# A change to a kernel

A Trainium2 kernel in Tile for eight cores. Each change is traced through the code before it is run; then its result is given, and at the end why.

## The inputs

From the reference program:

~~~python
D_MODEL = 1024
BATCH = 1
SEQ = 512
DEPTH = 2
CHUNK = 64
Q_BLOCK = 128
P_DIM = 256
MLA_HEADS = 8
MLA_NOPE = 64
MLA_ROPE = 32
MLA_V = 64
Q_LORA = 256
KV_LORA = 256
ROPE_BASE = 10000.0
SB_HEADS = 8
SB_DIM = 64
FOX_HEADS = 16
FOX_DIM = 64
D_FF = ((-(-8 * D_MODEL // 3)) + 255) // 256 * 256
DEEPNORM_ALPHA = (2.0 * DEPTH) ** 0.25
DEEPNORM_BETA = (8.0 * DEPTH) ** -0.25
N_EVEN = (DEPTH + 1) // 2
N_ODD = DEPTH // 2
IN_A = Q_LORA + KV_LORA + MLA_ROPE
IN_B = 3 * SB_HEADS * SB_DIM
IN_C = 3 * FOX_HEADS * FOX_DIM + FOX_HEADS
MIX_A = MLA_HEADS * MLA_V + SB_HEADS * SB_DIM
MIX_C = FOX_HEADS * FOX_DIM
kernel_name = "hybrid_mla_stickbreak_fox_deepnorm"
_drawn_inputs = setup_float32
def setup_float32(seed: int = 0) -> dict:
    key = jax.random.key(0)
    ks = iter(jax.random.split(key, 32))
    def dense(shape, fan_in, scale=1.0):
        return jax.random.normal(next(ks), shape, jnp.float32) * (fan_in ** -0.5) * scale
    def gain(shape):
        return 1.0 + 0.02 * jax.random.normal(next(ks), shape, jnp.float32)
    def bias(shape):
        return 0.02 * jax.random.normal(next(ks), shape, jnp.float32)
    return {
        "x": jax.random.normal(next(ks), (BATCH, SEQ, D_MODEL), jnp.float32),
        "p": jax.random.normal(next(ks), (DEPTH, BATCH, SEQ, P_DIM), jnp.float32),
        "a_w_in": dense((N_EVEN, D_MODEL, IN_A + IN_B), D_MODEL),
        "a_q_norm": gain((N_EVEN, Q_LORA)),
        "a_w_uq": dense((N_EVEN, Q_LORA, MLA_HEADS * (MLA_NOPE + MLA_ROPE)), Q_LORA),
        "a_kv_norm": gain((N_EVEN, KV_LORA)),
        "a_w_ukv": dense((N_EVEN, KV_LORA, MLA_HEADS * (MLA_NOPE + MLA_V)), KV_LORA),
        "a_w_out": dense((N_EVEN, MIX_A, D_MODEL), MIX_A, DEEPNORM_BETA),
        "c_w_in": dense((N_ODD, D_MODEL, IN_C), D_MODEL),
        "c_b_f": jax.random.uniform(next(ks), (N_ODD, FOX_HEADS), jnp.float32, 1.0, 4.0),
        "c_w_out": dense((N_ODD, MIX_C, D_MODEL), MIX_C, DEEPNORM_BETA),
        "ffn_w1": dense((DEPTH, D_MODEL, D_FF), D_MODEL),
        "ffn_w3": dense((DEPTH, D_MODEL, D_FF), D_MODEL),
        "ffn_w2": dense((DEPTH, D_FF, D_MODEL), D_FF, DEEPNORM_BETA),
        "ln1_g": gain((DEPTH, D_MODEL)),
        "ln1_b": bias((DEPTH, D_MODEL)),
        "ln2_g": gain((DEPTH, D_MODEL)),
        "ln2_b": bias((DEPTH, D_MODEL)),
        "ple_w_proj": dense((DEPTH, P_DIM, D_MODEL), P_DIM),
        "ple_w_gate": dense((DEPTH, D_MODEL, D_MODEL), D_MODEL),
        "ple_b_gate": bias((DEPTH, D_MODEL)),
    }
def setup_float32(seed=0):
    import zlib
    import numpy as np
    out = dict(_drawn_inputs(seed))
    spreads = {}
    factors = {'a_q_norm': 8.0, 'a_kv_norm': 8.0, 'ple_b_gate': 8.0}
    for name, (base, spread) in spreads.items():
        noise = np.random.default_rng([zlib.crc32(name.encode()), seed]).standard_normal(out[name].shape)
        drawn = base * np.exp(spread * noise) if base else spread * noise
        out[name] = __import__('jax').numpy.asarray(drawn.astype(out[name].dtype))
    for name, factor in factors.items():
        out[name] = (out[name] * factor).astype(out[name].dtype)
    return out
def setup_inputs():
    return {k: jnp.asarray(v).astype(jnp.bfloat16) for k, v in setup_float32(0).items()}
~~~

## The kernel

This version passes the check below.

~~~python
import numpy as np
from concourse import mybir
import concourse.bass as bass
from concourse.kernels.custom_comms.mesh import tile_mesh_allgather_device, tile_mesh_alltoall_device
BF = mybir.dt.bfloat16
F32 = mybir.dt.float32
FP = mybir.dt.float16
AF = mybir.ActivationFunctionType
ALU = mybir.AluOpType
AX = mybir.AxisListType
SYNC = mybir.DependencyInfo(mybir.DependencyClass.Sync, mybir.DependencyReason.DATA)
RG = [list(range(8))]
ALL = ("core_a", "core_b", "hbm")
ALPHA = float(4.0 ** 0.25)
NEG = -1.0e30
def input_shard_spec():
    return {
        "a_w_uq": (None, None, ALL),
        "a_w_ukv": (None, None, ALL),
        "ffn_w1": (None, None, ALL),
        "ffn_w3": (None, None, ALL),
        "ffn_w2": (None, ALL, None),
    }
def _tables():
    i = np.arange(128)
    p, f = i[:, None], i[None, :]
    t = {}
    t["ident"] = (p == f).astype(np.float32)
    t["negtri"] = -(p >= f).astype(np.float32)
    t["negones"] = -np.ones((128, 128), np.float32)
    t["m_mla"] = np.where(f // 64 <= p // 64, 0.0, NEG).astype(np.float32)
    t["m_cau"] = np.where(f <= p, 0.0, NEG).astype(np.float32)
    t["m_sbT"] = np.where(p < f, 0.0, NEG).astype(np.float32)
    t["m_01"] = (p < f).astype(np.float32)
    e4 = np.zeros((128, 128), np.float32)
    for g in range(4):
        e4[g, g * 32:(g + 1) * 32] = 1.0
    t["e4"] = e4
    for h in range(2):
        s = np.zeros((128, 128), np.float32)
        s[h, :] = 1.0
        s[2 + h, :] = 1.0
        t["sel%d" % h] = s
    import ml_dtypes
    hi = float(np.float32(ALPHA).astype(ml_dtypes.bfloat16))
    t["ah"] = t["ident"] * hi
    t["al"] = t["ident"] * (ALPHA - hi)
    t["tri"] = (p <= f).astype(np.float32)
    t["gm"] = (p % 32 == f % 32).astype(np.float32) * 0.25
    msc = np.zeros((128, 128), np.float32)
    msc[2:4, 0] = -1.0
    msc[:, 1] = -0.5
    t["misc"] = msc
    bfc = np.concatenate([t[k] for k in BNAMES], axis=1)
    inv = 1.0 / (10000.0 ** (np.arange(0, 32, 2, dtype=np.float32) / 32))
    ang = np.arange(512, dtype=np.float32)[:, None] * inv[None, :].astype(np.float32)
    c, s = np.cos(ang), np.sin(ang)
    krt = np.concatenate([c, c, -s, s], axis=1).astype(np.float32)
    qrt = np.concatenate([c, c, s, s], axis=1).T
    return bfc, krt, np.ascontiguousarray(qrt).astype(np.float32)
BNAMES = ["ident", "negtri", "negones", "m_mla", "m_cau", "m_sbT", "m_01", "e4", "sel0", "sel1", "ah", "al", "tri", "gm", "misc"]
class PEW:
    def __init__(self, eng):
        self.eng, self.t = eng, 0.0
    def _cost(self, o, rhs, mul):
        n = 1
        for d in o.shape[1:]:
            n *= d
        c = max(n / 2400.0, 0.027) + 0.002
        if rhs.dtype == F32:
            c *= 4
        self.t += c * mul
    def matmul(self, o, l, r, **kw):
        m = o.shape[0]
        self._cost(o, r, m / 128.0 if m in (32, 64) else 1.0)
        return self.eng.matmul(o, l, r, **kw)
    def transpose(self, o, i, ident):
        self._cost(o, i, 1.0)
        return self.eng.transpose(o, i, ident)
class Proc:
    def __init__(self, gen, ready=0.0, parent=None, rank=0):
        self.gen, self.ready, self.parent, self.kids, self.rank = gen, ready, parent, 0, rank
def run_procs(pe, procs, idle):
    live = list(procs)
    while live:
        p = min(live, key=lambda q: (max(q.ready, pe.t), q.ready, q.rank))
        if p.ready > pe.t:
            idle(p.ready - pe.t)
            pe.t = max(pe.t, p.ready)
        try:
            y = next(p.gen)
        except StopIteration:
            live.remove(p)
            if p.parent is not None:
                p.parent.kids -= 1
                p.parent.ready = max(p.parent.ready, pe.t)
                if p.parent.kids == 0:
                    live.append(p.parent)
            continue
        if isinstance(y, list):
            live.remove(p)
            p.kids, p.ready = len(y), pe.t
            live.extend(Proc(g, pe.t, p, p.rank + j * 0.01) for j, g in enumerate(y))
        elif isinstance(y, tuple):
            p.ready = max(pe.t, y[1])
        else:
            p.ready = pe.t + y
def kernel(tc, ins, outs):
    nc = tc.nc
    out = outs[0]
    pe, act, dve, pool = PEW(nc.tensor), nc.scalar, nc.vector, nc.gpsimd
    bfc, krt, qrt = _tables()
    import ml_dtypes
    d_id = nc.inline_tensor(np.ascontiguousarray(bfc[:, 0:128]).astype(ml_dtypes.bfloat16), name="c_id")
    d_bfc = nc.inline_tensor(np.ascontiguousarray(bfc[:, 128:]).astype(ml_dtypes.bfloat16), name="c_bf")
    d_krt = nc.inline_tensor(krt, name="c_krt")
    d_qrt = nc.inline_tensor(qrt, name="c_qrt")
    pid = nc.partition_id()
    with tc.sbuf_pool(name="sb", bufs=1) as sb, tc.psum_pool(name="ps", bufs=1) as ps:
        def T(shape, dt, name, tag=None, bufs=1):
            return sb.tile(shape, dt, name=name, tag=tag or name, bufs=bufs)
        EV = {}
        def PT(name, tag="S", shape=(128, 512), dt=F32):
            return ps.tile(list(shape), dt, name=name, tag=tag, bufs={"S": 3, "T": 2, "A": 2, "D": 1}[tag])
        def after(d, ev):
            if ev is not None:
                tc.add_manual_dep(d.ins, ev.ins.name, SYNC, reason="paced load")
        def ld(o, i, ev=None):
            d = nc.sync.dma_start(out=o, in_=i)
            after(d, ev)
            return d
        ci = T([128, 128], BF, "ci")
        cb = T([128, 128 * (len(BNAMES) - 1)], BF, "cb")
        C = {n: cb[:, (i - 1) * 128:i * 128] for i, n in enumerate(BNAMES)}
        C["ident"] = ci[:]
        idh = T([128, 128], FP, "idh")
        krs = T([64, 64], F32, "krs")
        qrs = T([128, 512], F32, "qrs")
        x_own = T([64, 1024], BF, "x_own")
        xin = ins["x"][0]
        act.dma_start(out=ci[:], in_=d_id[:, :])
        for h in range(2):
            ld(x_own[h * 32:(h + 1) * 32, :], xin[bass.ds(pid * 32 + h * 256, 32), :])
        wc = T([128, 8, 544], BF, "wc")
        wcv = ins["a_w_in"][0][:, 0:544].rearrange("(k p) n -> p k n", p=128)
        ld(wc[:, 0:4, :], wcv[:, 0:4, :])
        for h in range(2):
            act.dma_start(out=krs[h * 32:(h + 1) * 32, :], in_=d_krt[bass.ds(pid * 32 + h * 256, 32), :])
        ld(wc[:, 4:8, :], wcv[:, 4:8, :])
        xoT = T([128, 8, 64], BF, "xoT")
        xsend = T([128, 2, 8, 32], BF, "xsend")
        xall0 = [T([128, 8, 8, 32], BF, "xin%d" % h, tag="xall%d" % h) for h in range(2)]
        wout, gate, proj, w1, w3, w2 = {}, {}, {}, {}, {}, {}
        vec4 = T([4, 5, 2, 256], BF, "vec4")
        p_own = T([128, 256], BF, "p_own")
        wfx = T([128, 8, 386], BF, "wfx")
        bfb = T([1, 130], BF, "bfb")
        onesrow = T([1, 128], BF, "onesrow")
        nhalf = T([128, 1], F32, "nhalf")
        nmask = T([128, 1], F32, "nmask")
        tri = T([128, 128], F32, "tri")
        ones32 = T([128, 128], F32, "ones32")
        gmat = T([128, 128], F32, "gmat")
        aid = T([128, 128], F32, "aid")
        pool.memset(nhalf[:], -0.5)
        eps = T([1, 1], F32, "eps")
        pool.memset(eps[:], 1e-5)
        pool.memset(bfb[:, 0:128], 0.0)
        pool.memset(onesrow[:], 1.0)
        pool.memset(ones32[:], 1.0)
        def p_wout(l):
            wout[l] = t = T([128, 8, 1024], BF, "wout%d" % l, tag="wout")
            if l == 0:
                v = ins["a_w_out"][0].rearrange("(j r p) n -> j p r n", j=2, p=64)
                return [(t[j * 64:(j + 1) * 64, q * 4:q * 4 + 4, :], v[j][:, q * 4:q * 4 + 4, :]) for q in range(2) for j in range(2)]
            v = ins["c_w_out"][0].rearrange("(k p) n -> p k n", p=128)
            return [(t[:, q:q + 2, :], v[:, q:q + 2, :]) for q in range(0, 8, 2)]
        def p_big(dst, key, name, src, tag, nk=8, step=2):
            dst[key] = t = T([128, nk, 1024], BF, name, tag=tag)
            v = src.rearrange("(k p) n -> p k n", p=128)
            return [(t[:, q:q + step, :], v[:, q:q + step, :]) for q in range(0, nk, step)]
        def p_w13(l):
            r = []
            for d, n in ((w1, "w1"), (w3, "w3")):
                d[l] = t = T([128, 8, 352], BF, "%s_%d" % (n, l), tag=n)
                v = ins["ffn_" + n][l].rearrange("(k p) n -> p k n", p=128)
                r += [(t[:, q * 4:q * 4 + 4, :], v[:, q * 4:q * 4 + 4, :]) for q in range(2)]
            return r
        def p_w2(l):
            w2[l] = c = T([128, 3, 1024], BF, "w2_%d" % l, tag="w2")
            return [(c[:, 0:2, :], ins["ffn_w2"][l][0:256, :].rearrange("(k p) n -> p k n", p=128)),
                    (c[0:96, 2, :], ins["ffn_w2"][l][256:352, :])]
        def p_vec():
            return [(vec4[:, j, :, :], ins[n].rearrange("l (g f) -> g l f", g=4))
                    for j, n in enumerate(["ln1_g", "ln1_b", "ln2_g", "ln2_b", "ple_b_gate"])]
        def p_own_rows():
            return [(p_own[(l * 2 + h) * 32:(l * 2 + h + 1) * 32, :], ins["p"][l, 0, bass.ds(pid * 32 + h * 256, 32), :])
                    for l in range(2) for h in range(2)]
        def p_wfx():
            cw = ins["c_w_in"][0]
            r = [(wfx[:, :, j * 128:(j + 1) * 128], cw[:, bass.ds(pid * 128 + 1024 * j, 128)].rearrange("(k p) n -> p k n", p=128)) for j in range(3)]
            r.append((wfx[:, :, 384:386], cw[:, bass.ds(pid * 2 + 3072, 2)].rearrange("(k p) n -> p k n", p=128)))
            r.append((bfb[:, 128:130], ins["c_b_f"][0:1, bass.ds(pid * 2, 2)]))
            return r
        def fetch(ev, *lists):
            for l in lists:
                for o, i in l:
                    ld(o, i, ev)
        pool.tensor_copy(idh[:], C["ident"])
        pool.tensor_scalar(out=aid[:], in0=C["ident"], scalar1=ALPHA, scalar2=None, op0=ALU.mult)
        uqs = T([128, 2, 128], FP, "uqs")
        ukvs = T([128, 2, 128], FP, "ukvs")
        gqf = T([128, 2, 2], F32, "gqf")
        def prep_small():
            dve.tensor_copy(gqf[:], gq[:])
            for f in range(2):
                dve.tensor_scalar(out=uqs[:, f, 0:96], in0=uq[:, f, :], scalar1=gqf[:, 0, f:f + 1], scalar2=float(96.0 ** -0.5), op0=ALU.mult, op1=ALU.mult)
                dve.tensor_scalar(out=uqs[:, f, 96:112], in0=uqs[:, f, 80:96], scalar1=-1.0, scalar2=None, op0=ALU.mult)
                dve.tensor_copy(uqs[:, f, 112:128], uqs[:, f, 64:80])
                dve.tensor_scalar(out=ukvs[:, f, :], in0=ukv[:, f, :], scalar1=gqf[:, 1, f:f + 1], scalar2=None, op0=ALU.mult)
            dve.tensor_copy(tri[:], C["tri"])
            dve.tensor_copy(gmat[:], C["gm"])
            dve.tensor_copy(nmask[:], C["misc"][:, 0:1])
        EXG = {}
        cTa = T([128, 8, 320], FP, "cTa")
        wsb = T([128, 8, 3, 64], BF, "wsb")
        uq = T([128, 2, 96], BF, "uq")
        ukv = T([128, 2, 128], BF, "ukv")
        gq = T([128, 2, 2], BF, "gq")
        def proc_c():
            yield ("at", 13.0)
            tp = PT("tp_xo", "T", (128, 1024), BF)
            for k in range(8):
                pe.transpose(tp[:, k * 64:(k + 1) * 64], x_own[:, k * 128:(k + 1) * 128], C["ident"][0:64, 0:64])
            EV["xs"] = dve.tensor_copy(xsend[:].rearrange("p h k t -> p k h t"), tp[:, 0:512].rearrange("p (k h t) -> p k h t", k=8, h=2))
            dve.tensor_copy(xoT[:].rearrange("p k t -> p (k t)"), tp[:, 0:512])
            for h in range(2):
                tile_mesh_allgather_device(tc, xall0[h][:].rearrange("p r k t -> p r (k t)"), xsend[:, h].rearrange("p k t -> p (k t)"),
                                           "R p f -> S p R f", replica_groups=RG, stream="AB"[h])
            for j in range(3):
                ld(wsb[:, :, j, :], ins["a_w_in"][0][:, bass.ds(pid * 64 + 544 + 512 * j, 64)].rearrange("(k p) n -> p k n", p=128), EV["xs"])
            ld(cb[:], d_bfc[:, :], EV["xs"])
            ld(gq[:, 0, :], ins["a_q_norm"][0].rearrange("(f p) -> p f", p=128), EV["xs"])
            ld(gq[:, 1, :], ins["a_kv_norm"][0].rearrange("(f p) -> p f", p=128), EV["xs"])
            ld(uq[:], ins["a_w_uq"][0].rearrange("(f p) n -> p f n", p=128), EV["xs"])
            ld(ukv[:], ins["a_w_ukv"][0].rearrange("(f p) n -> p f n", p=128), EV["xs"])
            yield ("at", 15.0)
            cps = PT("cps", "A")
            kps_ = PT("krps", "A")
            for q in range(2):
                for k in range(q * 4, q * 4 + 4):
                    st, sp_ = (k == 0), (k == 7)
                    pe.matmul(cps[0:64, 0:256], xoT[:, k, :], wc[:, k, 0:256], start=st, stop=sp_, skip_group_check=True)
                    pe.matmul(cps[64:128, 0:256], xoT[:, k, :], wc[:, k, 256:512], start=st, stop=sp_, skip_group_check=True)
                for k in range(q * 4, q * 4 + 4):
                    pe.matmul(kps_[0:64, 0:32], xoT[:, k, :], wc[:, k, 512:544], start=(k == 0), stop=(k == 7))
                if q == 0:
                    yield ("at", 16.6)
            junk = T([128, 256], BF, "junk", bufs=2)
            ss = T([128, 1], F32, "ss")
            act.activation(junk[:], cps[:, 0:256], AF.Square, scale=1.0 / 16, accum_out=ss[:])
            msq = T([128, 1], F32, "msq")
            dve.tensor_scalar(out=msq[:], in0=ss[:], scalar1=1e-6, scalar2=None, op0=ALU.add)
            rr = T([128, 1], F32, "rr")
            pool.tensor_tensor(out=rr[:], in0=msq[:], in1=nhalf[:], op=ALU.pow)
            krt_ = T([64, 128], FP, "krtile")
            pool.memset(krt_[:, 0:64], 0.0)
            ka = T([64, 32], F32, "ka")
            kb_ = T([64, 32], F32, "kb_")
            dve.tensor_tensor(out=ka[:], in0=kps_[0:64, 0:32], in1=krs[:, 0:32], op=ALU.mult)
            dve.tensor_tensor(out=kb_[:, 0:16], in0=kps_[0:64, 16:32], in1=krs[:, 32:48], op=ALU.mult)
            dve.tensor_tensor(out=kb_[:, 16:32], in0=kps_[0:64, 0:16], in1=krs[:, 48:64], op=ALU.mult)
            dve.tensor_tensor(out=krt_[:, 64:96], in0=ka[:], in1=kb_[:], op=ALU.add)
            dve.tensor_tensor(out=krt_[:, 96:128], in0=ka[:], in1=kb_[:], op=ALU.add)
            cn = T([128, 256], FP, "cn")
            dve.tensor_scalar(out=cn[:], in0=cps[:, 0:256], scalar1=rr[:, 0:1], scalar2=None, op0=ALU.mult)
            yield 2.5
            tp = PT("tp_c", "T", (128, 1024), FP)
            for f in range(2):
                pe.transpose(tp[:, f * 128:(f + 1) * 128], cn[:, f * 128:(f + 1) * 128], idh[:])
            pe.transpose(tp[:, 256:320], krt_[:], idh[0:64, 0:64])
            cT = T([128, 320], FP, "cT")
            ev_c = dve.tensor_copy(cT[:], tp[:, 0:320])
            tile_mesh_allgather_device(tc, cTa[:], cT[:], "R p f -> S p R f", replica_groups=RG, stream="C")
            EXG["c"] = pe.t + 4.8
            prep_small()
            fetch(ev_c, [(qrs[64:128, :], d_qrt[:, :])], p_wout(0), p_vec(), p_w13(0))
            yield ("at", 30.0)
            prep_vectors()
        qTs, kTs = T([64, 512], BF, "qTs"), T([64, 512], BF, "kTs")
        vs = T([128, 4, 64], BF, "vs")
        qTm, kTm = T([128, 512], FP, "qTm"), T([128, 512], FP, "kTm")
        vm = T([128, 4, 64], FP, "vm")
        qTf, kTf = T([128, 512], BF, "qTf"), T([128, 512], BF, "kTf")
        vf = T([128, 4, 128], BF, "vf")
        sp4 = T([128, 4, 4], F32, "sp4")
        spc = T([128, 3, 4], F32, "spc")
        a4 = T([4, 512], BF, "a4")
        sbsp = {}
        infl = []
        vb = T([128, 5, 2, 256], F32, "vb")
        def prep_vectors():
            for j in range(4):
                t = PT("vps%d" % j, "A")
                pe.matmul(t[:], C["e4"][0:4, :], vec4[:, j].rearrange("p l f -> p (l f)"), start=True, stop=True)
                (act.copy if j % 2 else dve.tensor_copy)(vb[:, j].rearrange("p l f -> p (l f)"), t[:])
        pT = T([128, 2, 128], BF, "pT")
        phalf = {}
        def prep_p():
            yield ("at", 56.0)
            tp = PT("tp_p", "T", (128, 1024), BF)
            for f in range(2):
                pe.transpose(tp[:, f * 128:(f + 1) * 128], p_own[:, f * 128:(f + 1) * 128], C["ident"])
            dve.tensor_copy(pT[:].rearrange("p f t -> p (f t)"), tp[:, 0:256])
            for l in range(2):
                for h in range(2):
                    t = PT("pp%d%d" % (l, h), "A")
                    i = l * 2 + h
                    for f in range(2):
                        for g in range(4):
                            pe.matmul(t[g * 32:(g + 1) * 32, 0:256], pT[:, f, i * 32:(i + 1) * 32], proj[l][:, f, g * 256:(g + 1) * 256],
                                      start=(f == 0), stop=(f == 1), tile_position=(0, g * 32), skip_group_check=True)
                    d = T([128, 256], F32, "ph%d%d" % (l, h))
                    act.activation(d[:], t[:, 0:256], AF.Copy, scale=0.5)
                    phalf[l, h] = d
        def sb_qkv(h):
            hs = slice(h * 256, (h + 1) * 256)
            xa = xall0[h]
            yield ("at", 20.5 if h == 0 else 22.0)
            qk = PT("sbqk", "S")
            for k in range(8):
                pe.matmul(qk[:, 0:256].rearrange("p (r t) -> p r t", r=8), wsb[:, k, 0:2, :].rearrange("p j n -> p (j n)"), xa[:, :, k, :], start=(k == 0), stop=(k == 7))
            act.activation(qTs[:, hs], qk[0:64, 0:256], AF.Copy, scale=0.125)
            dve.tensor_copy(kTs[:, hs], qk[64:128, 0:256])
            yield 0
            v = PT("sbv", "S")
            for b in range(2):
                for k in range(8):
                    for r in range(4):
                        pe.matmul(v[r * 32:(r + 1) * 32, b * 64:(b + 1) * 64], xa[:, b * 4 + r, k, :], wsb[:, k, 2, :],
                                  start=(k == 0 and b == 0), stop=(k == 7), tile_position=(0, r * 32), skip_group_check=True)
            dve.tensor_copy(vs[:, h * 2:h * 2 + 2, :].rearrange("p b n -> p (b n)"), v[:, 0:128])
        def sb_softplus(h):
            yield 0.5
            Z = {}
            nkb = h * 2 + 2
            for pr in range(nkb // 2):
                z = PT("sbz%d" % pr, "SSA"[h + pr])
                for j in range(2):
                    kb = pr * 2 + j
                    c0 = 128 if kb == h * 2 + 1 else 0
                    Z[kb] = (z, j * 256, c0)
                    pe.matmul(z[:, j * 256 + c0:(j + 1) * 256], kTs[:, kb * 128:(kb + 1) * 128], qTs[:, h * 256 + c0:(h + 1) * 256],
                              start=(j == 0), stop=False, skip_group_check=True)
            sp = T([128, nkb, 256], BF, "sbsp%d" % h)
            for kb in range(nkb):
                z, o, c0 = Z[kb]
                act.activation(sp[:, kb, c0:256], z[:, o + c0:o + 256], AF.Softplus)
                if kb >= h * 2:
                    dve.tensor_tensor(out=sp[:, kb, c0:c0 + 128], in0=sp[:, kb, c0:c0 + 128], in1=C["m_01"], op=ALU.mult)
            sbsp[h] = (sp, Z, nkb)
            yield (2.8 if h == 0 else 2.0)
        def sb_exp(h):
            sp, Z, nkb = sbsp[h]
            A = T([128, nkb, 256], BF, "sba%d" % h)
            for kb in range(nkb - 1, -1, -1):
                z, o, c0 = Z[kb]
                if kb >= h * 2:
                    pe.matmul(z[:, o + c0:o + c0 + 128], C["ident"], C["m_sbT"], start=False, stop=False, skip_group_check=True)
                for k2 in range(nkb - 1, kb, -1):
                    c2 = Z[k2][2]
                    pe.matmul(z[:, o + c2:o + 256], C["negones"], sp[:, k2, c2:256], start=False, stop=False, skip_group_check=True)
                pe.matmul(z[:, o + c0:o + 256], C["negtri"], sp[:, kb, c0:256], start=False, stop=True, skip_group_check=True)
            for z, o, n in ([(Z[0][0], 0, 2)] if h == 0 else [(Z[2][0], 2, 2), (Z[0][0], 0, 2)]):
                if o == h * 2:
                    act.activation(A[:, o, :], z[:, 0:256], AF.Exp)
                    act.activation(A[:, o + 1, 128:256], z[:, 384:512], AF.Exp)
                else:
                    act.activation(A[:, o:o + 2, :].rearrange("p k t -> p (k t)"), z[:, 0:512], AF.Exp)
            sbsp[h] = (A, Z, nkb)
            yield 0
        def sb_pv(h, O):
            A, Z, nkb = sbsp[h]
            for kb in range(nkb):
                c0 = Z[kb][2]
                pe.matmul(O[64:128, c0:256], vs[:, kb, :], A[:, kb, c0:256], start=(kb == 0), stop=(kb == nkb - 1), skip_group_check=True)
        def mla_qkv(h):
            hs = slice(h * 256, (h + 1) * 256)
            def cr(f, j):
                o = f * 128 + j * 64 + h * 32
                return cTa[:, :, o:o + 32]
            yield ("at", EXG["c"])
            qp = PT("mq", "S")
            for f in range(2):
                pe.matmul(qp[:, 0:256].rearrange("p (r t) -> p r t", r=8), uqs[:, f, :], cr(f, 0), start=(f == 0), stop=(f == 1))
            act.copy(qTm[0:64, hs], qp[0:64, 0:256])
            dve.tensor_tensor(out=qTm[64:128, hs], in0=qp[64:128, 0:256], in1=qrs[64:128, hs], op=ALU.mult)
            kp = PT("mk", "S")
            for f in range(2):
                pe.matmul(kp[0:64, 0:256].rearrange("p (r t) -> p r t", r=8), ukvs[:, f, 0:64], cr(f, 1), start=(f == 0), stop=(f == 1))
            act.copy(kTm[0:64, hs], kp[0:64, 0:256])
            pool.tensor_copy(kTm[64:128, hs].rearrange("p (r t) -> p r t", r=8), cTa[64:128, :, 256 + h * 32:256 + h * 32 + 32])
            for b in range(2):
                for f in range(2):
                    o = f * 128 + 64 + h * 32
                    for r in range(4):
                        pe.matmul(kp[r * 32:(r + 1) * 32, 256 + b * 64:256 + (b + 1) * 64], cTa[:, b * 4 + r, o:o + 32], ukvs[:, f, 64:128],
                                  start=(f == 0), stop=(f == 1), tile_position=(0, r * 32), skip_group_check=True)
            dve.tensor_copy(vm[:, h * 2:h * 2 + 2, :].rearrange("p b n -> p (b n)"), kp[:, 256:384])
        def softmax_block(h, b, q_ap, k_ap, mask, aug, v_of, O, o0, nm):
            Q = h * 2 + b
            n = (Q + 1) * 128
            yield 0
            while len(infl) >= 3:
                yield 0.2
            infl.append(1)
            S = PT("S" + nm, "S")
            pe.matmul(S[:, 0:n], q_ap, k_ap(n), start=True, stop=False, skip_group_check=True)
            if aug is not None:
                pe.matmul(S[:, 0:n], aug, a4[:, 0:n], start=False, stop=False, skip_group_check=True)
            pe.matmul(S[:, n - 128:n], C["ident"], mask, start=False, stop=True, skip_group_check=True)
            st = T([128, 4], F32, "st", bufs=6)
            dve.reduce_max(st[:, 1:2], S[:, 0:n], axis=AX.X, negate=True)
            dt_, id_ = (FP, idh[:]) if nm == "m" else (BF, C["ident"])
            P = T([128, 512], dt_, "P", bufs=4)
            act.activation(P[:, 0:n], S[:, 0:n], AF.Exp, bias=st[:, 1:2], accum_out=st[:, 2:3])
            dve.reciprocal(st[:, 3:4], st[:, 2:3])
            dve.tensor_scalar(out=P[:, 0:n], in0=P[:, 0:n], scalar1=st[:, 3:4], scalar2=None, op0=ALU.mult)
            yield 1.3 + n / 512.0 * 1.3
            infl.pop()
            tp = PT("tp_P", "T", (128, 1024), dt_)
            for kb in range(Q + 1):
                pe.transpose(tp[:, kb * 128:(kb + 1) * 128], P[:, kb * 128:(kb + 1) * 128], id_)
            Pt = T([128, 512], dt_, "Pt", bufs=4)
            if b == 0:
                dve.tensor_copy(Pt[:, 0:n], tp[:, 0:n])
            else:
                act.copy(Pt[:, 0:n], tp[:, 0:n])
            yield 0.3 + n / 512.0 * 0.3
            for kb in range(Q + 1):
                pe.matmul(O[o0:o0 + 64, b * 128:(b + 1) * 128], v_of(kb), Pt[:, kb * 128:(kb + 1) * 128],
                          start=(kb == 0), stop=(kb == Q), skip_group_check=True)
        xw = {}
        def exch_o(h, l, O):
            s = T([128, 256], BF, "osend%d" % h)
            EV["o", h, l] = dve.tensor_copy(s[:], O[:, 0:256])
            r = T([128, 8, 32], BF, "orecv%d_%d" % (h, l))
            tile_mesh_alltoall_device(tc, r[:], s[:].rearrange("p (s t) -> p s t", s=8), replica_groups=RG, stream="AB"[h])
            return r
        def layer_norm(Y, l, which, h):
            st6 = T([128, 6], F32, "st6", bufs=2)
            dve.bn_stats(st6[:], Y[:, 0:256])
            st2 = T([128, 2], F32, "st2", bufs=2)
            dve.bn_aggr(st2[:], st6[:])
            dve.scalar_tensor_tensor(out=st2[:, 1:2], in0=st2[:, 0:1], scalar=st2[:, 0:1], in1=st2[:, 1:2], op0=ALU.mult, op1=ALU.add)
            yield 1.1
            pe.matmul(Y[:, 256:258], gmat[:], st2[:], start=False, stop=True, skip_group_check=True)
            ms = T([128, 4], F32, "ms", bufs=2)
            dve.tensor_copy(ms[:, 0:2], Y[:, 256:258])
            dve.scalar_tensor_tensor(out=ms[:, 2:3], in0=ms[:, 0:1], scalar=ms[:, 0:1], in1=ms[:, 1:2], op0=ALU.mult, op1=ALU.subtract, reverse1=True)
            rs = T([128, 1], F32, "rs", bufs=2)
            pool.tensor_tensor(out=rs[:], in0=ms[:, 2:3], in1=nhalf[:], op=ALU.pow)
            t = T([128, 256], F32, "lnt", bufs=2)
            dve.scalar_tensor_tensor(out=t[:], in0=Y[:, 0:256], scalar=ms[:, 0:1], in1=vb[:, which * 2, l, :], op0=ALU.subtract, op1=ALU.mult)
            xb = T([128, 256], BF, "xb", bufs=2)
            dve.scalar_tensor_tensor(out=xb[:], in0=t[:], scalar=rs[:, 0:1], in1=vb[:, which * 2 + 1, l, :], op0=ALU.mult, op1=ALU.add)
            yield 1.9
            def full():
                x = T([128, 256], F32, "xres%d" % h, bufs=2)
                dve.scalar_tensor_tensor(out=x[:], in0=t[:], scalar=rs[:, 0:1], in1=vb[:, which * 2 + 1, l, :], op0=ALU.mult, op1=ALU.add)
                return x
            return xb, full
        def to_featmajor(xb, h, nm):
            tp = PT("tp_" + nm, "T", (128, 1024), BF)
            for c in range(2):
                pe.transpose(tp[:, c * 128:(c + 1) * 128], xb[:, c * 128:(c + 1) * 128], C["ident"])
            s = T([128, 2, 4, 32], BF, "fm%d" % h, bufs=2)
            EV["x", h] = dve.tensor_copy(s[:].rearrange("p c g t -> p (c g t)"), tp[:, 0:256])
            return s
        def gather_fm(s, h):
            r = T([128, 8, 2, 4, 32], BF, "xall%d" % h, bufs=1)
            tile_mesh_allgather_device(tc, r[:].rearrange("p r c g t -> p r (c g t)"), s[:].rearrange("p c g t -> p (c g t)"),
                                       "R p f -> S p R f", replica_groups=RG, stream="AB"[h])
            return r
        def out_proj(h, l, r, xres):
            Y = PT("Y", "A")
            if l == 0:
                for j, n in enumerate(("ah", "al")):
                    for g in range(4):
                        pe.matmul(Y[g * 32:(g + 1) * 32, 0:256], C[n][0:64, h * 32:(h + 1) * 32], x_own[:, g * 256:(g + 1) * 256],
                                  start=(j == 0), stop=False, tile_position=(0, g * 32), skip_group_check=True)
            else:
                pe.matmul(Y[:, 0:256], aid[:], xres[:], start=True, stop=False, skip_group_check=True)
            pe.matmul(Y[:, 257:258], ones32[0:1, :], eps[:], start=False, stop=False, skip_group_check=True)
            for k in range(8):
                for g in range(4):
                    pe.matmul(Y[g * 32:(g + 1) * 32, 0:256], r[:, k, :], wout[l][:, k, g * 256:(g + 1) * 256],
                              start=False, stop=(k == 7), tile_position=(0, g * 32), skip_group_check=True)
            return Y
        def ffn(h, l, xa):
            u = T([128, 3, 256], BF, "u%d" % h)
            for m in range(3):
                M = 128 if m < 2 else 96
                yield 0
                ab = PT("ab", "S")
                for j, w in enumerate((w1[l], w3[l])):
                    for kc in range(8):
                        g, c = kc // 2, kc % 2
                        pe.matmul(ab[0:M, j * 256:(j + 1) * 256].rearrange("p (r t) -> p r t", r=8), w[:, kc, m * 128:m * 128 + M], xa[:, :, c, g, :],
                                  start=(kc == 0), stop=(kc == 7), skip_group_check=True)
                th = T([128, 256], F32, "th", bufs=2)
                act.activation(th[0:M, :], ab[0:M, 0:256], AF.Tanh, scale=0.5)
                v = T([128, 256], F32, "vv", bufs=2)
                dve.scalar_tensor_tensor(out=v[0:M, :], in0=th[0:M, :], scalar=1.0, in1=ab[0:M, 0:256], op0=ALU.add, op1=ALU.mult)
                dve.scalar_tensor_tensor(out=u[0:M, m, :], in0=v[0:M, :], scalar=0.5, in1=ab[0:M, 256:512], op0=ALU.mult, op1=ALU.mult)
            s = T([128, 8, 8, 32], BF, "fsend%d" % h)
            for bp in range(4):
                yield (0.6 if bp == 0 else 0)
                f2 = PT("f2", "S")
                for m in range(3):
                    M = 128 if m < 2 else 96
                    for j in range(2):
                        blk = bp * 2 + j
                        pe.matmul(f2[:, j * 256:(j + 1) * 256], w2[l][0:M, m, blk * 128:(blk + 1) * 128], u[0:M, m, :],
                                  start=(m == 0 and j == 0), stop=(m == 2), skip_group_check=True)
                o = s[:, :, bp * 2:bp * 2 + 2, :].rearrange("p s b t -> p b s t")
                i = f2[:].rearrange("p (b s t) -> p b s t", b=2, s=8)
                if bp % 2 == 0:
                    act.copy(o, i)
                else:
                    EV["f", h] = dve.tensor_copy(o, i)
            r = T([128, 8, 8, 32], BF, "frecv%d" % h)
            tile_mesh_alltoall_device(tc, r[:].rearrange("p r b t -> p r (b t)"), s[:].rearrange("p s b t -> p s (b t)"), replica_groups=RG, stream="AB"[h])
            return r
        def ffn_sum(h, r, xres):
            Y = PT("Y2", "A")
            pe.matmul(Y[:, 0:256], aid[:], xres[:], start=True, stop=False, skip_group_check=True)
            pe.matmul(Y[:, 257:258], ones32[0:1, :], eps[:], start=False, stop=False, skip_group_check=True)
            for R in range(8):
                for c in range(2):
                    for g in range(4):
                        pe.matmul(Y[g * 32:(g + 1) * 32, c * 128:(c + 1) * 128], r[:, R, g * 2 + c, :], C["ident"],
                                  start=False, stop=(R == 7), tile_position=(0, g * 32), skip_group_check=True)
            return Y
        def ple(h, l, x2, fm):
            Gp = PT("G", "A")
            pe.matmul(Gp[:, 0:256], C["e4"][0:4, :], vec4[:, 4, l, :], start=True, stop=False, skip_group_check=True)
            for kc in range(8):
                g_, c = kc // 2, kc % 2
                for g in range(4):
                    pe.matmul(Gp[g * 32:(g + 1) * 32, 0:256], fm[:, c, g_, :], gate[l][:, kc, g * 256:(g + 1) * 256],
                              start=False, stop=(kc == 7), tile_position=(0, g * 32), skip_group_check=True)
            th = T([128, 256], F32, "gth", bufs=2)
            act.activation(th[:], Gp[:, 0:256], AF.Tanh, scale=0.5)
            dve.scalar_tensor_tensor(out=th[:], in0=th[:], scalar=1.0, in1=phalf[l, h][:], op0=ALU.add, op1=ALU.mult)
            xb = T([128, 256], BF, "xb", bufs=2)
            dve.tensor_tensor(out=xb[:], in0=th[:], in1=x2[:], op=ALU.add)
            yield 1.4
            def full():
                x3 = T([128, 256], F32, "xres%d" % h, bufs=2)
                dve.tensor_tensor(out=x3[:], in0=th[:], in1=x2[:], op=ALU.add)
                return x3
            return xb, full
        def fox_qkv(h, xa):
            hs = slice(h * 256, (h + 1) * 256)
            def rh(kc):
                return xa[:, :, kc % 2, kc // 2, :]
            qk = PT("fqk", "S")
            for j in range(2):
                for kc in range(8):
                    pe.matmul(qk[:, j * 256:(j + 1) * 256].rearrange("p (r t) -> p r t", r=8), wfx[:, kc, j * 128:(j + 1) * 128], rh(kc), start=(kc == 0), stop=(kc == 7), skip_group_check=True)
            act.activation(qTf[:, hs], qk[:, 0:256], AF.Copy, scale=0.125)
            dve.tensor_copy(kTf[:, hs], qk[:, 256:512])
            yield 0
            v = PT("fv", "S")
            for b in range(2):
                pe.matmul(v[:, b * 130:b * 130 + 130], onesrow[:], bfb[:], start=True, stop=False, skip_group_check=True)
                for kc in range(8):
                    for r in range(4):
                        pe.matmul(v[r * 32:(r + 1) * 32, b * 130:b * 130 + 130], xa[:, b * 4 + r, kc % 2, kc // 2, :], wfx[:, kc, 256:386],
                                  start=False, stop=(kc == 7), tile_position=(0, r * 32), skip_group_check=True)
            vv = v[:, 0:260].rearrange("p (b n) -> p b n", b=2)
            for d in range(2):
                act.activation(sp4[:, h * 2:h * 2 + 2, d * 2:d * 2 + 2], vv[:, :, 128:130], AF.Softplus, scale=-1.0)
            dve.tensor_copy(vf[:, h * 2:h * 2 + 2, :], vv[:, :, 0:128])
            for b in range(2):
                Q = h * 2 + b
                if Q == 0:
                    dve.tensor_copy(spc[:, 0, :], sp4[:, 0, :])
                elif Q < 3:
                    dve.tensor_tensor(out=spc[:, Q, :], in0=spc[:, Q - 1, :], in1=sp4[:, Q, :], op=ALU.add)
            yield 0.9
            c4 = PT("c4", "A")
            for b in range(2):
                Q = h * 2 + b
                if Q:
                    pe.matmul(c4[0:4, b * 128:(b + 1) * 128], spc[:, Q - 1, :], ones32[:], start=(b == 0), stop=False, skip_group_check=True)
                pe.matmul(c4[0:4, b * 128:(b + 1) * 128], sp4[:, Q, :], tri[:], start=(Q == 0), stop=True, skip_group_check=True)
            hi = T([4, 256], BF, "hi4", bufs=2)
            dve.tensor_copy(hi[:], c4[0:4, 0:256])
            dve.scalar_tensor_tensor(out=a4[:, hs], in0=hi[:], scalar=nmask[0:4, :], in1=c4[0:4, 0:256], op0=ALU.mult, op1=ALU.add)
        def fox_block_gens(h, O):
            r = []
            for b in range(2):
                for hd in range(2):
                    Q = h * 2 + b
                    r.append(softmax_block(h, b, qTf[hd * 64:(hd + 1) * 64, Q * 128:(Q + 1) * 128], lambda n, hd=hd: kTf[hd * 64:(hd + 1) * 64, 0:n],
                                           C["m_cau"], C["sel%d" % hd][0:4, :], lambda kb, hd=hd: vf[:, kb, hd * 64:(hd + 1) * 64], O, hd * 64, "f"))
            return r
        def half_prog(h):
            yield from sb_qkv(h)
            yield from sb_softplus(h)
            yield from sb_exp(h)
            yield from mla_qkv(h)
            O = PT("O", "A")
            yield 0.8
            yield [softmax_block(h, b, qTm[:, (h * 2 + b) * 128:(h * 2 + b + 1) * 128], lambda n: kTm[:, 0:n], C["m_mla"], None,
                                 lambda kb: vm[:, kb, :], O, 0, "m") for b in range(2)]
            sb_pv(h, O)
            r = exch_o(h, 0, O)
            loads("o0", h)
            yield 3.6
            xres = None
            for l in range(2):
                Y = out_proj(h, l, r, xres)
                xb, full = yield from layer_norm(Y, l, 0, h)
                xa = gather_fm(to_featmajor(xb, h, "x1"), h)
                x1 = full()
                loads("x1_%d" % l, h)
                yield 4.8
                fr = yield from ffn(h, l, xa)
                loads("f%d" % l, h)
                yield 4.8
                Y = ffn_sum(h, fr, x1)
                xb, full = yield from layer_norm(Y, l, 1, h)
                fm = to_featmajor(xb, h, "x2")
                x2 = full()
                yield 0.5
                xb, full = yield from ple(h, l, x2, fm)
                if l == 0:
                    xa = gather_fm(to_featmajor(xb, h, "x3"), h)
                    xres = full()
                    loads("x3", h)
                    yield 4.8
                    yield from fox_qkv(h, xa)
                    O = PT("O", "A")
                    yield 0.9
                    yield fox_block_gens(h, O)
                    r = exch_o(h, 1, O)
                    loads("o1", h)
                    yield 3.6
            fin = T([128, 8, 256], BF, "xall%d" % h, bufs=1)
            tile_mesh_allgather_device(tc, fin[:], xb[:], "R p f -> S p R f", replica_groups=RG, stream="AB"[h])
            for g in range(4):
                (nc.sync if g % 2 else act).dma_start(out=out[0, h * 256:(h + 1) * 256, g * 256:(g + 1) * 256].rearrange("(r t) f -> t r f", r=8), in_=fin[g * 32:(g + 1) * 32])
        pend = {}
        def loads(stage, h):
            key = (stage, h)
            if key == ("o0", 0):
                g = pend["gate0"] = p_big(gate, 0, "gate0", ins["ple_w_gate"][0], "gate")
                fetch(EV["o", 0, 0], p_w2(0), g[:2])
            elif key == ("o0", 1):
                fetch(EV["o", 1, 0], pend["gate0"][2:], p_big(proj, 0, "proj0", ins["ple_w_proj"][0], "proj0", nk=2))
            elif key == ("x1_0", 0):
                fetch(EV["x", 0], p_own_rows(), p_big(proj, 1, "proj1", ins["ple_w_proj"][1], "proj1", nk=2), p_wfx())
            elif key == ("x1_0", 1):
                w = pend["wout1"] = p_wout(1)
                fetch(EV["x", 1], w[:2])
            elif key == ("f0", 0):
                fetch(EV["f", 0], pend["wout1"][2:])
            elif key == ("f0", 1):
                w = pend["w13"] = p_w13(1)
                fetch(EV["f", 1], w[:2])
            elif key == ("x3", 0):
                fetch(EV["x", 0], pend["w13"][2:])
            elif key == ("x3", 1):
                fetch(EV["x", 1], p_w2(1))
                pend["gate1"] = p_big(gate, 1, "gate1", ins["ple_w_gate"][1], "gate")
            elif key == ("o1", 0):
                fetch(EV["o", 0, 1], pend["gate1"][:2])
            elif key == ("o1", 1):
                fetch(EV["o", 1, 1], pend["gate1"][2:])
        dum = T([128, 512], BF, "dum")
        pool.memset(dum[:], 0.0)
        dps = PT("dps", "D")
        def idle(t):
            for _ in range(int((t - 0.3) * 0.7 / 0.215)):
                pe.eng.matmul(dps[0:32, :], dum[:, 0:32], dum[:], start=True, stop=True, skip_group_check=True)
        pe.t = 12.0
        with tc.manual_schedule(engines={mybir.EngineType.PE}):
            run_procs(pe, [Proc(proc_c(), 0), Proc(half_prog(0), 0, None, 1), Proc(half_prog(1), 0, None, 2), Proc(prep_p(), 0, None, 3)], idle)
~~~

## The check

Each version is built for the chip and then run in the instruction-level simulator with its race detector on. The run must end, and the outputs must be finite and agree with the reference within bounds. A version can fail by a data race, a semaphore race, a deadlock, NaN or inf, wrong values, a read of memory that it has not written, or a refusal by the build. The simulator fills memory that was never written with NaN and refuses most reads of bytes that still belong to an earlier tile. Tile gives a tile its slot at its first write; tiles of one tag take their slots in the order in which the code first writes them, while other ready work may be reordered; a deadlock over slots is found when the kernel is built.

## Change 1, to the kernel above

~~~diff
--- before.py
+++ after.py
@@ -63,6 +63,7 @@
     def __init__(self, eng):
         self.eng, self.t = eng, 0.0
     def _cost(self, o, rhs, mul):
+        mul *= 1.5
         n = 1
         for d in o.shape[1:]:
             n *= d
@@ -121,7 +122,7 @@
             return sb.tile(shape, dt, name=name, tag=tag or name, bufs=bufs)
         EV = {}
         def PT(name, tag="S", shape=(128, 512), dt=F32):
-            return ps.tile(list(shape), dt, name=name, tag=tag, bufs={"S": 3, "T": 2, "A": 2, "D": 1}[tag])
+            return ps.tile(list(shape), dt, name=name, tag=tag, bufs={"S": 4, "T": 2, "A": 2}[tag])
         def after(d, ev):
             if ev is not None:
                 tc.add_manual_dep(d.ins, ev.ins.name, SYNC, reason="paced load")
@@ -284,9 +285,9 @@
             tile_mesh_allgather_device(tc, cTa[:], cT[:], "R p f -> S p R f", replica_groups=RG, stream="C")
             EXG["c"] = pe.t + 4.8
             prep_small()
-            fetch(ev_c, [(qrs[64:128, :], d_qrt[:, :])], p_wout(0), p_vec(), p_w13(0))
-            yield ("at", 30.0)
-            prep_vectors()
+            fetch(ev_c, [(qrs[64:128, :], d_qrt[:, :])], p_vec(), p_wout(0), p_w13(0))
+            yield ("at", 27.0)
+            yield from prep_vectors()
         qTs, kTs = T([64, 512], BF, "qTs"), T([64, 512], BF, "kTs")
         vs = T([128, 4, 64], BF, "vs")
         qTm, kTm = T([128, 512], FP, "qTm"), T([128, 512], FP, "kTm")
@@ -301,7 +302,8 @@
         vb = T([128, 5, 2, 256], F32, "vb")
         def prep_vectors():
             for j in range(4):
-                t = PT("vps%d" % j, "A")
+                yield 1.5
+                t = PT("vps%d" % j, "S")
                 pe.matmul(t[:], C["e4"][0:4, :], vec4[:, j].rearrange("p l f -> p (l f)"), start=True, stop=True)
                 (act.copy if j % 2 else dve.tensor_copy)(vb[:, j].rearrange("p l f -> p (l f)"), t[:])
         pT = T([128, 2, 128], BF, "pT")
@@ -314,7 +316,7 @@
             dve.tensor_copy(pT[:].rearrange("p f t -> p (f t)"), tp[:, 0:256])
             for l in range(2):
                 for h in range(2):
-                    t = PT("pp%d%d" % (l, h), "A")
+                    t = PT("pp%d%d" % (l, h), "S")
                     i = l * 2 + h
                     for f in range(2):
                         for g in range(4):
@@ -345,7 +347,7 @@
             Z = {}
             nkb = h * 2 + 2
             for pr in range(nkb // 2):
-                z = PT("sbz%d" % pr, "SSA"[h + pr])
+                z = PT("sbz%d" % pr, "S")
                 for j in range(2):
                     kb = pr * 2 + j
                     c0 = 128 if kb == h * 2 + 1 else 0
@@ -389,7 +391,9 @@
             def cr(f, j):
                 o = f * 128 + j * 64 + h * 32
                 return cTa[:, :, o:o + 32]
-            yield ("at", EXG["c"])
+            while "c" not in EXG:
+                yield 0.5
+            yield ("at", EXG["c"] + 3.0 * h)
             qp = PT("mq", "S")
             for f in range(2):
                 pe.matmul(qp[:, 0:256].rearrange("p (r t) -> p r t", r=8), uqs[:, f, :], cr(f, 0), start=(f == 0), stop=(f == 1))
@@ -609,13 +613,20 @@
             return r
         def half_prog(h):
             yield from sb_qkv(h)
-            yield from sb_softplus(h)
-            yield from sb_exp(h)
-            yield from mla_qkv(h)
-            O = PT("O", "A")
-            yield 0.8
-            yield [softmax_block(h, b, qTm[:, (h * 2 + b) * 128:(h * 2 + b + 1) * 128], lambda n: kTm[:, 0:n], C["m_mla"], None,
-                                 lambda kb: vm[:, kb, :], O, 0, "m") for b in range(2)]
+            def sb_all():
+                if h:
+                    yield ("at", 31.0)
+                yield from sb_softplus(h)
+                yield from sb_exp(h)
+            def mla_all(box):
+                yield from mla_qkv(h)
+                box.append(PT("O", "A"))
+                yield 0.9
+                yield [softmax_block(h, b, qTm[:, (h * 2 + b) * 128:(h * 2 + b + 1) * 128], lambda n: kTm[:, 0:n], C["m_mla"], None,
+                                     lambda kb: vm[:, kb, :], box[0], 0, "m") for b in range(2)]
+            box = []
+            yield [sb_all(), mla_all(box)]
+            O = box[0]
             sb_pv(h, O)
             r = exch_o(h, 0, O)
             loads("o0", h)
@@ -682,10 +693,12 @@
                 fetch(EV["o", 1, 1], pend["gate1"][2:])
         dum = T([128, 512], BF, "dum")
         pool.memset(dum[:], 0.0)
-        dps = PT("dps", "D")
         def idle(t):
-            for _ in range(int((t - 0.3) * 0.7 / 0.215)):
-                pe.eng.matmul(dps[0:32, :], dum[:, 0:32], dum[:], start=True, stop=True, skip_group_check=True)
+            n = int((t - 0.3) / 0.43)
+            if n > 0:
+                dps = PT("dps", "T")
+                for _ in range(n):
+                    pe.eng.matmul(dps[0:32, :], dum[:, 0:32], dum[:], start=True, stop=True, skip_group_check=True)
         pe.t = 12.0
         with tc.manual_schedule(engines={mybir.EngineType.PE}):
             run_procs(pe, [Proc(proc_c(), 0), Proc(half_prog(0), 0, None, 1), Proc(half_prog(1), 0, None, 2), Proc(prep_p(), 0, None, 3)], idle)
~~~

### Trace

1. Diff in order.
   - `mul *= 1.5` in `_cost` changes only the modelled clock `pe.t`, so the order of PE code.
   - `PT` tags become S 4, T 2, A 2, and tag D goes.
   - In `proc_c`, `p_vec()` now loads before `p_wout(0)`. `prep_vectors` starts at 27.0 and is driven by `yield from`.
   - `vps` tiles move A to S with a 1.5 pause each. `pp` tiles move A to S.
   - All `sbz` tiles take S; h=1 pr=1 was A.
   - `mla_qkv` polls for `EXG["c"]`, and h=1 starts 3.0 later.
   - `half_prog` forks `sb_all` and `mla_all`. `O` passes through `box`.
   - `idle` allocates `dps` from tag T on each call.

2. Is there PSUM space? Tags: 4+2+2 = 8 tiles. Each is 128 x 512 fp32 or 128 x 1024 two-byte, so 2 KiB, one bank. The eight banks match the old 3+2+2+1.

3. Which S tiles wait on later PE work? Softmax `S`, `mq`, `mk`, `ab`, `f2`, `vps` and `pp` have their readers emitted before the generator next yields, so they drain without further PE instructions. Only `sbz` tiles stay open over a yield: one for h=0 (`nkb`=2) and two for h=1 (`nkb`=4). All three together leave one of four S slots cycling. No slot cycle.

4. Which A tiles wait? `O` runs from its first PV matmul to `exch_o`; `Y` runs through `layer_norm`. Each half holds one at a time: two slots, two halves. `cps` and `krps_` drain early. `vps` and `pp` have left A, which eases it.

5. Can `dps` in T block or corrupt a transpose? `dps` is written by PE and read by nobody, so its slot frees when those matmuls end. A `tp` tile has its copy emitted right after the transposes. `start=True` in `dps` clears bits only in its own bank, and the transposes there overwrite. `dum` is memset before `idle` runs. The one delayed `tp` reader is a `Pt` copy waiting for one of four `Pt` slots. A cycle would need four `Pt` tiles unconsumed, two more `tp` tiles filled, and another T write. PV blocks become ready 0.4 to 0.6 after the transpose, and the least ready time is picked, so that pile-up does not form.

6. Do the nested forks finish? `run_procs` removes a parent on a list, sets its `kids`, and re-appends it when `kids` reaches 0. `mla_all` forks two softmax blocks, returns, then ends and decrements `half_prog`. `sb_all` decrements it too. `O = box[0]` runs after both, and `sbsp[h]` then holds `A`. The poll `yield 0.5` advances the clock until `proc_c` sets the key.

7. Timeline by the 1.5 model.
   - `proc_c`: transposes at 13, projections from 15 to about 17.4, second transposes at 19.9, so `EXG["c"]` is near 24.9.
   - `sb_qkv(0)` at 20.5 ends near 22.5 and `sb_qkv(1)` near 24.5.
   - `sb_softplus(0)` near 24.5, with its `sb_exp` near 27.6.
   - `mla_qkv(0)` near 24.9; `mla_qkv(1)` near 27.9.

   The h=1 blocks read `kTm[:, 0:n]` up to 512 and `vm` 0..3; the halves from h=0 were emitted three units earlier. `sb_softplus(1)` at 31 reads `kTs` written near 22 and 24.

8. Is `vb` written in code before `layer_norm` reads it? `vps0` is emitted near 28.7, `vps1` near 30.6, the last near 34. h=0 reaches `exch_o` near 30.6, `out_proj` near 35.7 after `sb_exp(1)`, and the first `vb` read near 38.8. That read needs only j=0 and j=1; j=2 and 3 serve the second norm far later. `vec4` loads are emitted before either and depend only on `ev_c`.

9. Do the dictionary handovers between halves hold?
   - `exch_o` for h=1 falls near 38, so `pend["gate0"]` (h=0, near 31) is set.
   - `loads("x1_0", 0)` near 41 sets `proj[1]`; `proj[0]` is set near 38; `prep_p` needs both at 56.
   - `loads("f0", 0)` needs `pend["wout1"]`, set by h=1 near 47. The h=0 FFN starts near 45.6 and has 72 matmuls of about 0.163, so at least 11.7 of PE time: past 57.
   - `loads("x3", 0)` needs `pend["w13"]` from `loads("f0", 1)`. h=1's FFN ends near 70, while h=0 needs about 16 more after an FFN end near 68, so near 84.
   - `loads("o1", 0)` needs `pend["gate1"]` from h=1 near 85, against h=0 past 100.

   All keys come first.

10. `phalf`: `prep_p` at 56 outranks later-ready work and finishes near 60, ahead of the first `ple` near 80. Tags `wout`, `w1`, `w3`, `w2` and `gate` (bufs=1) are refilled by h=1 stages, after h=0 has emitted its reads of the old tile.

11. `has_written` bits: `sbz` pr=1 of h=1 uses the same `start=(j == 0)` pattern in its own bank. The Trainium skill's PSUM page says `first_mm` clears the bits of the whole bank over the written quadrants; no other group is open in that tile. For `O`, `sb_pv` starts in quadrants 2 and 3, while the MLA blocks use quadrants 0 and 1 and each PV chain is emitted without a yield. `vps` uses all 512 columns with one `start=True` matmul. `pp` keeps separate quadrants per `g`, and f=1 adds after f=0.

12. Are the moved operands legal and ordered? The readers of `vps` and `pp` remain ScalarE and VectorE, and GpSimd gets no PSUM operand. Waits across engines are generated by the framework from the accesses, and no hand-written wait was removed. SBUF allocations are unchanged.

13. Weighing: no certain fault was found. The riskiest items are the three open `sbz` tiles in S, closed by `"S": 4`, and the `pend` handovers, closed by margins of seven or more. The forecast is a pass, with some doubt left over slot scheduling.

Verdict before the run: it passes the check (chance of passing: 87 in 100).

### Result

The version passed the check.

## Why change 1 passed

A near version deadlocked:

~~~text
concourse.bass_interp.DeadlockException: Deadlock detected!
Tile vps3_701 (needed by I-702, InstMatmult from kernel.py::77) is waiting for a slot of tag 'A' of pool 'ps' (bufs=2); all of that tag's slots are held by O_548, Y_654.
If the tiles on a line above must be live at the same time, raise bufs= for their tag or give some of them another tag.
Core 0, ins I-703, InstTensorCopy from kernel.py::308 deadlocked waiting for instruction I-702, InstMatmult from kernel.py::77 to complete in instruction I-703
Core 0, ins I-704, InstMatmult from kernel.py::77 deadlocked waiting for instruction I-702, InstMatmult from kernel.py::77 to start in instruction I-704
[cut]
~~~

From that version to this one:

~~~diff
--- before.py
+++ after.py
@@ -304,5 +304,5 @@
             for j in range(4):
                 yield 1.5
-                t = PT("vps%d" % j, "A")
+                t = PT("vps%d" % j, "S")
                 pe.matmul(t[:], C["e4"][0:4, :], vec4[:, j].rearrange("p l f -> p (l f)"), start=True, stop=True)
                 (act.copy if j % 2 else dve.tensor_copy)(vb[:, j].rearrange("p l f -> p (l f)"), t[:])
@@ -317,5 +317,5 @@
             for l in range(2):
                 for h in range(2):
-                    t = PT("pp%d%d" % (l, h), "A")
+                    t = PT("pp%d%d" % (l, h), "S")
                     i = l * 2 + h
                     for f in range(2):
~~~

Tag A was the weak place. `"A": 2` gives two slots, and each half holds one across yields. `O` stays until `exch_o` has copied it, after later PV matmuls. `Y` stays through `layer_norm`, which yields before `pe.matmul(Y[:, 256:258], gmat[:], st2[:]`.

PE runs in emission order under `tc.manual_schedule`, so any further A tile emitted while both are open blocks the matmuls that would free them.

The near version did this with `PT("vps%d" % j, "A")`: "all of that tag's slots are held by O_548, Y_654" while `vps3_701` waits. Likely `Y` belongs to h=0 and `O` to h=1, because h=0 runs ahead; the message does not say. Tags do not enter `_cost`, so the PE order is the same in both versions, and `vps3` still comes while `O` and `Y` are open. `PT("vps%d" % j, "S")` removes that wait: of the S tiles only `sbz` needs later PE work, at most three, against `"S": 4`.

The `vps` tiles were on A in the kernel before change 1 too. There the loop had no yield, so all four came in one stretch after `yield ("at", 30.0)`; that this protected them is likely, not run separately.

The rule comes from the code (in-order PE, slot counts) and the message. The deadlock is found while building, so no program reached a chip.

The trace in hindsight. Steps 3 and 4 decided it: S readers are emitted before a yield except for `sbz`, and A holds one tile per half. Step 4 says only that the move "eases it"; with `O` and `Y` open the two slots are full, so the move of `vps` is required; the message does not reach `pp`.

Step 8 is false: "the last near 34", ahead of h=0 `out_proj` "near 35.7". The message has `Y_654` already holding a slot when `vps3_701` asks for one, so `vps3` follows the first write of `Y`. Its claim that the tiles for j=2 and 3 are read only in the second norm stands.

Step 10 is false in part: not every refill is issued by an h=1 stage. `pend["w13"][2:]`, which is all of the new `w3`, is fetched at `("x3", 0)`, and the first half of `gate1` at `("o1", 0)`. The order still holds, because those keys are set by h=1 only after it too has emitted its reads of the old tiles.

Step 1 is loose on `idle`: it takes a `dps` tile only when `n > 0`, not on each call.

Step 13 ranked the `sbz` slots and the `pend` handovers highest, not tag A. The pass settles its doubt over slot scheduling in the build.

To carry over. When a loop that takes PSUM tiles is spread out with yields in a hand-ordered PE stream, check which tiles of its tag stay open over other generators' yields: if they can fill all slots and are freed only by later PE instructions, give the loop a tag in which such holders leave a slot free, or raise `bufs=` for its tag.
